# A change to a kernel

A Trainium2 kernel in raw Bass. Each change is traced through the code before it is run; then its result is given, and at the end why.

## The inputs

From the reference program:

~~~python
D_MODEL = 1024
BATCH = 1
SEQ = 512
DEPTH = 1
CHUNK = 64
POOL_WIDTH = D_MODEL // 2
POOL_GROUPS = 4
POOL_GROUP_DIM = POOL_WIDTH // POOL_GROUPS
POOL_WINDOWS = (2, 4, 8, 16)
CONV_WIDTH = D_MODEL // 2
CONV_K = 31
D_FF = 4 * D_MODEL
IN_COLS = POOL_WIDTH + 2 * CONV_WIDTH + 2 * D_MODEL
EPS = 1e-6
NSA_HEADS = 8
NSA_KV_GROUPS = 2
NSA_HPG = NSA_HEADS // NSA_KV_GROUPS
NSA_HEAD_DIM = 64
N_NSA_BRANCH = 3
CMP_LEN = 32
CMP_STRIDE = 16
CMP_HIDDEN = 128
SLC_LEN = 64
SLC_TOPK = 16
WINDOW = 512
Q_BLOCK = 128
FORCE_SCORE = 1.0e4
GLA_HEADS = 4
GLA_DK = 64
GLA_DV = 128
GLA_GATE_RANK = 16
GLA_GATE_TAU = 16.0
GLA_CHUNK = 64
ROPE_THETA = 500000.0
ROPE_DIM = NSA_HEAD_DIM // 4
D_FF_2 = (8 * D_MODEL + 3 * 256 - 1) // (3 * 256) * 256
NEG_INF = -1e30
NSA_Q_COLS = NSA_HEADS * NSA_HEAD_DIM
NSA_KV_COLS = N_NSA_BRANCH * 2 * NSA_KV_GROUPS * NSA_HEAD_DIM
NSA_GATE_COLS = NSA_HEADS * N_NSA_BRANCH
GLA_QK_COLS = GLA_HEADS * GLA_DK
GLA_V_COLS = GLA_HEADS * GLA_DV
def setup_inputs(seed=0):
    out = dict(first_inputs(seed))
    for name, value in second_inputs(seed + 1).items():
        if name != "x":
            out[name + "_2"] = value
    return out
def setup_inputs(seed=0):
    import zlib
    import numpy as np
    out = dict(_drawn_inputs(seed))
    spreads = {}
    factors = {'conv_b': 2.851,
     'conv_ln_b': 5.95,
     'norm_mix_2': 6.48,
     'cmp_pe_k_2': 8.0,
     'cmp_pe_v_2': 38.038,
     'cmp_k_w1_2': 3.97,
     'cmp_k_w2_2': 4.038,
     'gla_gate_b_2': 5.708,
     'gla_norm_2': 8.0,
     'norm_ffn_2': 17.057}
    for name, (base, spread) in spreads.items():
        noise = np.random.default_rng([zlib.crc32(name.encode()), seed]).standard_normal(out[name].shape)
        drawn = base * np.exp(spread * noise) if base else spread * noise
        out[name] = jnp.asarray(drawn.astype(out[name].dtype))
    for name, factor in factors.items():
        out[name] = (out[name] * factor).astype(out[name].dtype)
    return out
~~~

## The kernel

This version passes the check below. Parts that the changes do not touch are left out, as marked.

~~~python
import itertools
import numpy as np
import concourse.bass as bass
from concourse import mybir
from contextlib import ExitStack
P = 128
T = 512
D = 1024
KT = D // P
TT = T // P
POOL_G = 4
CONV_K = 31
CONV_C = 512
CC = CONV_C // P
EPS = 1e-6
SLAB = 256
HEADS, HD = 8, 64
N_CMP = 31
GLA_H, GLA_DK, GLA_DV = 4, 64, 128
# ... lines 20 to 77 left out
def build(nc, a, out):
# ... lines 79 to 86 left out
    HHI, HLO = at("h_hi", [KT, T], f32r, 16), at("h_lo", [KT, T], f32r, 32)
# ... lines 88 to 93 left out
    INV = {n: at(f"inv{n}", [P], f32, CB + 0.5 * (1 + j)) for j, n in enumerate((1024, 512, 128))}
    PV, CW = at("param_cols", [P], f32, CB + 2), at("conv_cols", [P], f32, CB + 2.5)
    RECIP = at("recip", [POOL_G, 16], f32, CB + 3)
    EPSB = at("eps", [1], f32, CB + 3.25)
# ... lines 98 to 123 left out
    UP = [at(f"u_padded{i}", [16 + T], f32, R1 + (72.5, 84.5)[i]) for i in range(2)]
# ... lines 125 to 135 left out
    MSUM = [at(f"mlp_sums{i}", [3, 4, P], f32, kb) for i, kb in enumerate((80, R1 + 82))]
# ... lines 137 to 148 left out
    G = [nc.alloc_psum_tensor(f"gemm{i}", [P, T], f32) for i in range(4)]
    M = [nc.alloc_psum_tensor(f"misc{i}", [P, T], f32) for i in range(4)]
    ctx = ExitStack()
    sems = {}
    def S(name):
        if name not in sems:
            sems[name] = ctx.enter_context(nc.semaphore(name))
        return sems[name]
    raw_ready = [S(f"raw_ready{i}") for i in range(RING)]
# ... lines 158 to 164 stand in the diff
    N_UP, FIRST7 = 16, 4
    MLP_PHASES = []
    for u in range(N_UP):
        MLP_PHASES.append((f"up{u}", 1, 2 if u < FIRST7 else 0))
# ... lines 169 to 171 left out
    PH, s_at, b_at = {}, 0, 0
# ... lines 173 to 176 left out
        PH[name] = (s_at, n, b_at, bps)
        s_at, b_at = s_at + n, b_at + n * bps
    N_SLABS = s_at
    BLOCKS_BEFORE = []
# ... lines 181 to 187 stand in the diff
            return S(f"up_raw_ready{EARLY[s]}"), 16 * PIECES[s]
        if in_mlp(s):
            return mlp_raw_ready((s - ML) % 3), MLP_RAW_BASE[(s - ML) % 3] + 32 * ((s - ML) // 3 + 1)
        return raw_ready[SLOT[s]], ring_pieces(SLOT[s], s) + (32 * len(range(2, N_ML, 3)) if s >= ML and SLOT[s] == 0 else 0)
# ... lines 192 to 197 left out
    def evac_at(m, i=0, per=0):
        return evac[m % 4], m // 4 + 2 + i * (per // 4)
# ... lines 200 to 215 left out
    def raw_of(s):
        return EARLY_RAW[EARLY[s]] if s in EARLY else MRAW[(s - ML) % 3] if in_mlp(s) else RAW[SLOT[s]]
    def hi_of(s):
        return EARLY_HI[EARLY[s]] if s in EARLY else MHI[(s - ML) % 2] if in_mlp(s) else WHI[SLOT[s]]
    def lo_of(s):
        return EARLY_LO[EARLY[s]] if s in EARLY else MLO[(s - ML) % 3] if in_mlp(s) else WLO[SLOT[s]]
# ... lines 222 to 226 left out
    UP_JOINS = 9
# ... lines 228 to 246 left out
    w_in, w_po, w_co, w_o = (tiles(a[n][0]) for n in ("w_in", "w_pool_out", "w_conv_out", "w_o"))
# ... lines 248 to 258 left out
    RG = at("gla_gate", [GLA_H, T], f32, R1 + 24)
# ... lines 260 to 279 left out
    OBHI, OBLO = at("ob_hi", [4, T], f32r, R1 + 40), at("ob_lo", [4, T], f32r, R1 + 48)
# ... lines 281 to 283 left out
    VBD = at("v_cmp_blocks", [2, 4 * HD], f32, R1 + 82)
    W2 = [at(f"cmp_w2_{i}", [HD], f32, CB + 6 + 0.25 * i) for i in range(2)]
    HT, HX = at("cmp_tanh", [P], f32, R1 + 64.5), at("cmp_hidden", [P], f32, R1 + 65)
# ... lines 287 to 294 left out
    OAHI, OALO = at("oa_hi", [4, T], f32r, R1 + 66), at("oa_lo", [4, T], f32r, R1 + 56)
    AHI, ALO = at("ffn_in_hi", [8, 4, T // 2], f32r, R1), at("ffn_in_lo", [8, 4, T // 2], f32r, R1 + 32)
    ASUM = at("ffn_in_sums", [4, 4, T // 2], f32, R1 + 48)
    FRAW = [at(f"ffn_raw{i}", [KT, SLAB], f32, kb) for i, kb in enumerate((R1 + 64, 48, 64))]
    FLO_ = [at(f"ffn_lo{i}", [KT, SLAB], f32r, kb) for i, kb in enumerate((R1 + 64, 48, 64))]
    FHI_ = [at(f"ffn_hi{i}", [KT, SLAB], f32r, kb) for i, kb in enumerate((56, 72))]
# ... lines 301 to 303 left out
    XGN, FUP = at("x_gained_pair", [2, T], f32, R1 + 72), at("ffn_up", [2, T], f32, R1 + 84)
    FGATE = at("ffn_gate", [2, T], f32, SB + 4)
# ... lines 306 to 328 left out
    SIDE = [slice(0, HALF), slice(HALF, T)]
# ... lines 330 to 336 stand in the diff
    UP7 = N_UP - FIRST7
    PRODUCTS_0, JOINED_0, COPIED_0, SUMMED_0, PARTS_0, GAINED_0 = 7 * UP7, UP_JOINS * UP7, UP7, 3 * UP7, 4, KT
    PART_OF = {1: 1, 7: 1, 5: 2, 6: 2, 4: 2, 2: 3, 3: 3}
    LEFT_OF = {1: 0, 2: 2, 4: 3, 5: 4, 6: 5, 7: 6, 3: 7}
    ORDER = (1, 6, 7, 5, 2, 4, 3)
    U2_AT, U3_AT, U4_AT, C22_AT, C11_AT, C21_AT, C12_AT, SCALED_AT = range(1, 9)
# ... lines 343 to 349 stand in the diff
        return (S("copied"), COPIED_0 + n + 1) if p == 1 else joined_at(n, {6: U2_AT, 7: U3_AT, 5: C22_AT, 2: C11_AT, 4: C21_AT, 3: C12_AT}[p])
# ... lines 351 to 357 left out
        before = ring_pieces(n - 1, SF - 1) if n else 32 * (1 + len(range(1, N_ML, 3)))
# ... lines 359 to 365 left out
    def _(sp):
        for t in range(TT):
            sp.dma_start(XTOK[:, t, :], a["x"][0, t * P:(t + 1) * P, :]).then_inc(S(f"x_loaded{t}"), 16)
        def load(s, pieces):
# ... lines 370 to 399 left out
        def halves(s, w, k0, c0, kts=KT):
            h, raw = kts // 2, raw_of(s)
            return [(raw[:, 0:h, :], w[:, k0:k0 + h, c0:c0 + SLAB]),
                    (raw[:, h:kts, :], w[:, k0 + h:k0 + kts, c0:c0 + SLAB])]
        def run(name, w, k0=0, c0=0, kts=KT):
            s0, n = PH[name][0:2]
            for j in range(n):
# ... lines 407 to 414 stand in the diff
                                 (CMPM32[:], a["c_cmp_mask"].rearrange("p (t n) -> p t n", n=32)),
                                 *[(W2G[16 * r:16 * r + 16, :], a["gla_gate_w2_2"][0]) for r in range(4)]]:
                    sp.dma_start(dst, src).then_inc(S("consts_loaded"), 16)
                sp.dma_start(POOLW[:], a["pool_w"][0].rearrange("g c d -> c g d")).then_inc(S("pool_w_loaded"), 16)
# ... lines 419 to 428 left out
        for name, n, _ in MLP_PHASES:
            for j in range(n):
                s = PH[name][0] + j
                if name == "down_end":
                    if j == 3:
                        raw = raw_of(PH["small"][0])
# ... lines 435 to 443 left out
        s0 = PH["small"][0]
# ... lines 445 to 452 left out
        s0 = PH["merge_b"][0]
# ... lines 454 to 467 left out
        s0 = PH["branch2"][0]
# ... lines 469 to 506 left out
    def _(pe):
        def gemm(s, m, kts, col0, hi, lo, ready=None):
# ... lines 509 to 517 left out
            mm.then_inc(S("block_full"), 1)
        def slab(s, hi, lo, kts=range(KT), ready=None):
            pe.wait_ge(S("lo_done"), s + 1)
            for b in range(2):
                gemm(s, BLOCKS_BEFORE[s] + b, kts, P * b, hi, lo, ready if b == 0 else None)
        def h(t):
# ... lines 524 to 556 stand in the diff
            return mm
# ... lines 558 to 571 left out
                x_transpose(t, k)
# ... lines 573 to 586 stand in the diff
            pe.wait_ge(S("pooled_ready"), g + 1)
            nc.tensor.matmul(M[g][:], POOLW[:, g, :], PLD[:, g, :], start=True, stop=True).then_inc(S("mixed"), 1)
        run("in", h(HHI), h(HLO), lo_slab=12, slabs=1)
        s, m = PH["in"][0] + 13, BLOCKS_BEFORE[PH["in"][0] + 13]
        pe.wait_ge(S("lo_done"), s + 1)
# ... lines 592 to 606 left out
        def half_depth(name, j, hi, lo, first=0, count=4):
            s0, _, b0, _ = PH[name]
            pe.wait_ge(S("lo_done"), s0 + j + 1)
            for b in range(first, first + count):
# ... lines 611 to 616 left out
                mm.then_inc(S("block_full"), 1)
        for c in range(CC):
            pe.wait_ge(S("lsq_ready"), c + 1)
# ... lines 620 to 631 stand in the diff
        for j in range(2):
            half_depth("conv_out", j, CHI, CLO)
        hlo = KT
        run("wo", h(HHI), h(HLO), ready=h_ready(hlo), slabs=3)
# ... lines 636 to 799 left out
        s0, _, m0, _ = PH["small"]
# ... lines 801 to 936 left out
        for hd in range(GLA_H):
            pe.wait_ge(S("gla_sq_ready"), hd + 1)
            bank = take(0) if hd == 0 else bank
            nc.tensor.matmul(bank[32 * hd:32 * hd + 32, :], INV[128][:, 0:32], SQH[hd], start=True, stop=True).then_inc(S("gla_mean"), 1)
        gate_block(2)
# ... lines 942 to 948 stand in the diff
# ... lines 949 to 951 left out
# ... lines 952 to 958 stand in the diff
            m, b = BLOCKS_BEFORE[s] + x % 2, x % 2
            if first == 0:
                pe.wait_ge(S("lo_done"), s + 1)
# ... lines 962 to 1077 left out
        s0, _, b0, _ = PH["branch2"]
# ... lines 1079 to 1092 left out
        def product(n, p):
            f_, (_, sums_hi, sums_lo) = SEVENS[n], sums_of(n)
            pe.wait_ge(S("lo_done"), SPLIT_AT[f_] + PART_OF[p])
            earlier = done_at(n, p) - 5
            if earlier >= 0:
                pe.wait_ge(*p_read(earlier // 7, ORDER[earlier % 7]))
            bank, a_ = p_bank(n, p), LEFT_OF[p]
            for pair in range(4):
                hi = right_of(FHI_[f_ % 2], sums_hi, p, pair)
                lo = right_of(FLO_[f_ % 3], sums_lo, p, pair)
                for i, (w_, x) in enumerate(((hi, AHI), (hi, ALO), (lo, AHI))):
                    mm = nc.tensor.matmul(bank[:, 0:HALF], w_, x[:, a_, pair, :], start=pair == 0 and i == 0,
                                          stop=pair == 3 and i == 2)
            mm.then_inc(S("products"), 1)
        def up_block(w, b, between=lambda k: None):
            f_, m = W_SLAB[w] + 1, PH[f"fup{w}"][2] + b
            if b == 0:
                pe.wait_ge(S("lo_done"), SPLIT_AT[f_] + 1)
            pe.wait_ge(evac[m % 4], m // 4 + 1)
            for k in range(KT):
                between(k)
                a_ = 2 * (k % 2)
                for n, (w_, x) in enumerate(((FHI_[f_ % 2], AHI), (FHI_[f_ % 2], ALO), (FLO_[f_ % 3], AHI))):
                    mm = nc.tensor.matmul(G[m % 4][:].rearrange("p (a n) -> p a n", n=HALF), w_[:, k, P * b:P * b + P],
                                          x[:, a_:a_ + 2, k // 2, :], start=k == 0 and n == 0, stop=k == KT - 1 and n == 2)
            mm.then_inc(S("block_full"), 1)
# ... lines 1119 to 1164 left out
        up_block(0, 0, lambda k: spread_rstd(M[1], FFN_ROOT) if k == 3 else None)
        up_block(0, 1)
        product(0, 1)
# ... lines 1168 to 1176 stand in the diff
        last_down(0, 0, 0, 12)
# ... lines 1178 to 1235 left out
    def _(act):
# ... lines 1237 to 1245 left out
        def split_hi(s):
            if s < N_SLABS:
                act.wait_ge(*raw_full(s))
                if in_mlp(s):
                    mlp_hi_space(s)
                elif s in HI_AFTER:
                    act.wait_ge(*mlp_done(HI_AFTER[s]))
                    if HI_AFTER[s] == N_ML - 1:
                        act.wait_ge(S("right_full"), 4)
                elif s in PREV:
                    act.wait_ge(S("block_full"), BLOCKS_BEFORE[PREV[s] + 1])
                nc.scalar.activation(part(hi_of(s), s), part(raw_of(s), s), ACT.Copy).then_inc(S("hi_done"), SLABS_AT[s])
# ... lines 1258 to 1263 left out
        def run(name, evacuate, lo_slab=0, slabs=None):
            s0, n, b0, bps = PH[name]
            n = slabs or n
            s0, b0 = s0 + lo_slab, b0 + lo_slab * bps
            for i in range(n // 2):
                for j in range(2):
                    s = s0 + 2 * i + j + 1
                    if s not in EARLY:
# ... lines 1272 to 1278 stand in the diff
            if t:
# ... lines 1280 to 1282 left out
        root.inc(nc.scalar.activation(ROOT4[:], SUM4[:], ACT.Sqrt, scale=1.0 / D, bias=EPSB[:]))
# ... lines 1284 to 1290 stand in the diff
            act.wait_ge(S("x_transposed"), X_ORDER.index(k) + 1)
            nc.scalar.activation(XT[:, k, :], G[b][:], ACT.Copy).then_inc(evac[b], 1)
        for k in (4, 5, 6):
            act.wait_ge(S("x_transposed"), X_ORDER.index(k) + 1)
# ... lines 1295 to 1332 left out
        nc.scalar.activation(GT[:, 14, :], G[2][:], ACT.Tanh, scale=0.5).then_inc(evac[2], 1)
# ... lines 1334 to 1337 left out
            nc.scalar.activation(PLD[:, c, :], CV[:, c, :], ACT.Square).then_inc(S("lsq_ready"), 1)
# ... lines 1339 to 1345 stand in the diff
            act.wait_ge(S("ln_ready"), c + 1)
            if c >= 2:
                act.wait_ge(S("silu_ready"), c - 1)
            nc.scalar.activation(SQ[c % 2][:], CV[:, c, :], ACT.Tanh, scale=0.5).then_inc(S("ln_tanh"), 1)
# ... lines 1350 to 1361 left out
        s0, _, b0, _ = PH["wo"]
# ... lines 1363 to 1445 left out
        def up_copy(u):
            act.wait_ge(*up_done(u, 1))
            if u > FIRST7:
                act.wait_ge(*up_joined(u - 1, UP_C11))
            nc.scalar.activation(MP1[:], up_bank(u, 1)[:, 0:HALF], ACT.Copy).then_inc(S("copied"), 1)
# ... lines 1451 to 1476 left out
        up_odd_hi(FIRST7)
        up_square(6)
        up_square(7)
# ... lines 1480 to 1490 stand in the diff
            if paired:
# ... lines 1492 to 1501 left out
        s0, _, b0, _ = PH["down_end"]
        small = PH["small"][0]
        for k in range(KT):
            if k in (0, 2, 4):
                split_hi(s0 + k // 2 + 1)
            if k == 4:
                act.wait_ge(*raw_full(small))
                for hi, raw in zip(small_groups(SMW, 0), small_groups(SMRAW, 0)):
                    ins = nc.scalar.activation(hi, raw, ACT.Copy)
# ... lines 1511 to 1547 left out
        s0, _, m0, _ = PH["small"]
        A_, same = nc.scalar.activation, Count(S("scalar_step"))
        def split(j):
            split_hi(s0 + j)
        def copy_out(m, dst, func=ACT.Copy, **kw):
# ... lines 1553 to 1574 left out
        for hd in range(2):
# ... lines 1576 to 1580 left out
        for hd in range(2):
            v_out(hd)
        for hd in range(2):
            copy_mirrored(m0 + 7 + hd, VS[hd])
# ... lines 1585 to 1591 stand in the diff
                same.inc(A_(HS[j][:], HS[j][:], ACT.Abs))
# ... lines 1593 to 1645 left out
        for hd in range(GLA_H):
            A_(OSB[:, hd, :], M[hd][:], ACT.Copy).then_inc(read[hd], 1)
        for hd in range(GLA_H):
            act.wait_ge(read[hd], (13, 12, 12, 12)[hd])
            A_(SQH[hd], OSB[:, hd, :], ACT.Square).then_inc(S("gla_sq_ready"), 1)
        act.wait_ge(S("gla_mean"), GLA_H)
        A_(RS4[:], M[0][:], ACT.Sqrt, bias=EPSB[:]).then_inc(read[0], 1)
        split(14)
        A_(TMP16[:, 0:1], EPSB[:], ACT.Tanh)
        for hd in range(GLA_H):
            act.wait_ge(S("ob_ready"), hd + 1)
# ... lines 1657 to 1664 stand in the diff
# ... lines 1665 to 1719 left out
        s0 = PH["branch2"][0]
# ... lines 1721 to 1731 left out
        s0, _, b0, _ = PH["wout"]
# ... lines 1733 to 1740 left out
        def even_hi(f_):
            hi_space(f_)
            act.wait_ge(S("summed"), SUMMED_0 + 2 * SEVEN_OF[f_] + 1)
            A_(upper(FHI_[f_ % 2], 0), upper(FRAW[f_ % 3], 0), ACT.Copy).then_inc(S("hi_done"), 1)
        def sums_hi(f_):
            act.wait_ge(S("summed"), SUMMED_0 + 2 * SEVEN_OF[f_] + 2)
            sums, sums_h, _ = sums_of(SEVEN_OF[f_])
            A_(sums_h[:], sums[:], ACT.Copy).then_inc(S("hi_done"), 1)
        def odd_hi(f_):
            A_(upper(FHI_[f_ % 2], 1), upper(FRAW[f_ % 3], 1), ACT.Copy).then_inc(S("hi_done"), 1)
        def down_hi(f_):
            if f_ < N_SLABS - SF:
                hi_space(f_)
                act.wait_ge(*ffn_raw_full(f_))
                A_(part(FHI_[f_ % 2], SF + f_), part(FRAW[f_ % 3], SF + f_), ACT.Copy).then_inc(S("hi_done"), 1)
# ... lines 1756 to 1790 left out
        def copy_p1(n):
            act.wait_ge(S("products"), PRODUCTS_0 + done_at(n, 1))
            if n:
# ... lines 1794 to 1806 stand in the diff
            A_(SQ[b][:], FGATE[:, b, :], ACT.Tanh, scale=0.5).then_inc(S("ffn_tanh"), 1)
        odd_hi(2)
# ... lines 1809 to 1833 stand in the diff
                sums_hi(f_ + 3)
                odd_hi(f_ + 3)
        act_hi(N_W - 1, 0)
        act_hi(N_W - 1, 1)
        s0, _, b0, _ = PH["fdown2"]
# ... lines 1839 to 1865 left out
# ... lines 1866 to 1875 stand in the diff
        step = Count(S("vector_step"))
        def split_lo(s):
            if s < N_SLABS:
                dve.wait_ge(S("hi_done"), s + 1)
                V.tensor_tensor(part(lo_of(s), s), part(raw_of(s), s), f(part(hi_of(s), s)), SUB).then_inc(S("lo_done"), SLABS_AT[s])
# ... lines 1881 to 1892 left out
        def run(name, evacuate, lo_slab=0, slabs=None):
            s0, n, b0, bps = PH[name]
            n = slabs or n
            s0, b0 = s0 + lo_slab, b0 + lo_slab * bps
            for i in range(n // 2):
                for j in range(2):
                    s = s0 + j + 1 + 2 * i
                    if s not in EARLY:
                        split_lo(s)
                    for b in range(bps):
                        evacuate(bps * j + b, b0 + bps * j + b, i)
# ... lines 1904 to 1932 left out
            V.tensor_tensor(HLO[:, k, :], HN[:, k, :], f(HHI[:, k, :]), SUB).then_inc(S("hlo_ready"), 1)
# ... lines 1934 to 2025 left out
# ... lines 2026 to 2032 stand in the diff
# ... lines 2033 to 2053 left out
            V.scalar_tensor_tensor(HLO[:, k, :], HS[k % 2][:], 0.5, f(HHI[:, k, :]), MUL, SUB).then_inc(S("hlo_ready"), 1)
# ... lines 2055 to 2076 left out
                        V.scalar_tensor_tensor(HLO[:, k + 4 * i, :], HS[k % 2][:], scale, f(HHI[:, k + 4 * i, :]), MUL, SUB).then_inc(S("hlo_ready"), 1)
        def nothing(j, m, i):
            pass
        s0, _, b0, _ = PH["wo"]
# ... lines 2081 to 2126 left out
            V.tensor_tensor(f_lo(t), FF[t % 2][:], f(f_hi(t)), SUB).then_inc(S("hlo_ready"), 1)
# ... lines 2128 to 2161 left out
        def up_odd_lo(u):
            s = PH[f"up{u}"][0]
            dve.wait_ge(S("hi_done"), s + 1)
            V.tensor_tensor(upper(lo_of(s), 1), upper(raw_of(s), 1), f(upper(hi_of(s), 1)), SUB).then_inc(S("lo_done"), 1)
        def up_join(u, p, dst, added):
            dve.wait_ge(*up_done(u, p))
            V.tensor_tensor(dst, added[:], up_bank(u, p)[:, 0:HALF], ADD).then_inc(S("joined"), 1)
        def up_u2(u):
            dve.wait_ge(*up_copied(u))
            up_join(u, 6, MU2[:], MP1)
        def up_u3(u):
            dve.wait_ge(*up_joined(u, UP_U2))
            up_join(u, 7, MU3[:], MU2)
# ... lines 2175 to 2189 left out
            V.scalar_tensor_tensor(RL[b][:], RL[b][:], 0.0, RSTD[:], MAX, MUL).then_inc(S("joined"), 1)
# ... lines 2191 to 2206 left out
        up_odd_lo(FIRST7)
        up_evac(6)
        up_evac(7)
# ... lines 2210 to 2233 stand in the diff
            if not paired:
# ... lines 2235 to 2248 left out
        s0, _, b0, _ = PH["down_end"]
        small = PH["small"][0]
# ... lines 2251 to 2294 left out
        s0, _, m0, _ = PH["small"]
# ... lines 2296 to 2299 left out
        def scaled_out(m, dst, by=1.0):
# ... lines 2301 to 2309 left out
            V.tensor_tensor(HLO[:, k, :], HN[:, k, :], f(HHI[:, k, :]), SUB).then_inc(S("hlo_ready"), 1)
# ... lines 2311 to 2329 left out
        for j in range(5, 7):
# ... lines 2331 to 2337 stand in the diff
            at_ = n // 2 - 1 if l < LEVELS else P - 1
# ... lines 2339 to 2352 left out
        def pick(l):
            for hd in range(GLA_H):
# ... lines 2355 to 2360 left out
                else:
                    for odd in range(2):
                        mask = (LEVM[:, l, ::-1] if odd else LEVM[:, l, :]).unsqueeze(1).broadcast_to([P, 2, P])
                        ins = V.copy_predicated(chunks(A[:, hd, :])[:, odd:TT:2, :], mask, chunks(M[hd][:])[:, odd:TT:2, :])
# ... lines 2365 to 2399 left out
        def rope(n):
            dst, swapped = (KR[:, n, :], RK[:, n, :]) if n < 2 else (QT[:, n - 2, :], QT[:, n - 2, :])
# ... lines 2402 to 2404 left out
            V.tensor_tensor(dst, swapped, HS[n % 2][:], ADD).then_inc(S("ropes_ready"), 1)
# ... lines 2406 to 2408 left out
        dve.wait_ge(S("rope_loaded"), 32)
# ... lines 2410 to 2416 stand in the diff
        rope(0)
# ... lines 2418 to 2422 left out
        gla_normed(3)
# ... lines 2424 to 2430 stand in the diff
        dve.wait_ge(S("cmp_full"), 1)
# ... lines 2432 to 2434 left out
        for g in range(2):
            for q in range(4):
                ins = V.tensor_scalar(VBD[32 * q:32 * q + 32, g, HD * q:HD * q + HD], M[1][0:32, HD * g:HD * g + HD], 0.5, None, MUL)
        ins.then_inc(read[1], 1)
        for hd in range(GLA_H):
# ... lines 2440 to 2510 left out
        def even_lo(f_):
            dve.wait_ge(S("hi_done"), SPLIT_AT[f_] + 1)
            V.tensor_tensor(upper(FLO_[f_ % 3], 0), upper(FRAW[f_ % 3], 0), f(upper(FHI_[f_ % 2], 0)), SUB).then_inc(S("lo_done"), 1)
        def sums_lo(f_):
            dve.wait_ge(S("hi_done"), SPLIT_AT[f_] + 2)
            sums, sums_h, sums_l = sums_of(SEVEN_OF[f_])
            V.tensor_tensor(sums_l[:], sums[:], f(sums_h[:]), SUB).then_inc(S("lo_done"), 1)
        def odd_lo(f_):
            dve.wait_ge(S("hi_done"), SPLIT_AT[f_] + 3)
            V.tensor_tensor(upper(FLO_[f_ % 3], 1), upper(FRAW[f_ % 3], 1), f(upper(FHI_[f_ % 2], 1)), SUB).then_inc(S("lo_done"), 1)
        def down_lo(f_):
            if f_ < N_SLABS - SF:
                dve.wait_ge(S("hi_done"), SPLIT_AT[f_] + 1)
                V.tensor_tensor(part(FLO_[f_ % 3], SF + f_), part(FRAW[f_ % 3], SF + f_), f(part(FHI_[f_ % 2], SF + f_)), SUB).then_inc(S("lo_done"), 1)
# ... lines 2525 to 2542 left out
        s0, _, b0, _ = PH["wout"]
# ... lines 2544 to 2561 left out
        def join(n, p, out_, added):
# ... lines 2563 to 2569 stand in the diff
        def join_u3(n):
            dve.wait_ge(*joined_at(n, U2_AT))
            join(n, 7, JU3[:], JU2[:])
        def join_u4_c22(n):
            join(n, 5, JU4[:], JU2[:])
            dve.wait_ge(*joined_at(n, U3_AT))
            join(n, 5, joined_into(n)[:, 1, SIDE[1]], JU3[:])
        def join_c11_c21(n):
            join(n, 2, joined_into(n)[:, 0, SIDE[0]], JP1[:])
            join(n, 4, joined_into(n)[:, 0, SIDE[1]], JU3[:])
        def join_c12(n):
# ... lines 2581 to 2606 stand in the diff
            dve.wait_ge(S("fhi_ready"), F2 + tile + 1)
            V.scalar_tensor_tensor(ACTL[:, tile % KT, :], FUP[:, b, :], 0.5, f(ACTH[:, tile % KT, :]), MUL, SUB).then_inc(S("hlo_ready"), 1)
        even_lo(2)
# ... lines 2610 to 2613 left out
        for b in range(2):
            m = PH["fgate0"][2] + b
# ... lines 2616 to 2636 stand in the diff
            odd_lo(f_ + 1)
# ... lines 2638 to 2657 stand in the diff
            if 2 <= w < N_W - 1:
# ... lines 2659 to 2670 left out
        s0, _, b0, _ = PH["fdown2"]
# ... lines 2672 to 2694 left out
    def _(pool):
        Q = nc.gpsimd
        Q.memset(VP[:, :, 0:30], 0.0).then_inc(S("pads_ready"), 1)
        gstep = Count(S("gpsimd_step"))
        def window_sum(g):
            pool.wait_ge(*evac_at(2 * CC + g))
            src = UP[g % 2]
            for l in range(g + 1):
                sh, lo = 1 << l, (2 << l) - 1
                dst = S2[l % 2]
# ... lines 2705 to 2708 left out
                ins = Q.tensor_tensor(dst[:, lo:16 + T], src[:, lo:16 + T], src[:, lo - sh:16 + T - sh], ADD)
                if l < g:
                    gstep.inc(ins)
                else:
                    ins.then_inc(S("window_summed"), 1)
                src = dst
# ... lines 2715 to 2721 stand in the diff
        for g in range(POOL_G):
            window_sum(g)
        def merge_sum(name, base, lo_base):
# ... lines 2725 to 2842 left out
        def merge_split_lo(s):
            pool.wait_ge(S("hi_done"), s + 1)
            pool.wait_ge(S("lo_done"), s)
            for k in range(0, KT, 2):
                ins = Q.tensor_tensor(lo_of(s)[:, k:k + 2, :], raw_of(s)[:, k:k + 2, :], f(hi_of(s)[:, k:k + 2, :]), SUB)
# ... lines 2848 to 2852 left out
        def weight_sums(n):
# ... lines 2854 to 2859 left out
            raw, t = FRAW[f_ % 3], sums_of(n)[0]
# ... lines 2861 to 2865 left out
# ... lines 2866 to 2882 stand in the diff
# ... lines 2883 to 2906 left out
~~~

## The check

Each version is built for the chip and then run in the instruction-level simulator with its race detector on. The run must end, and the outputs must be finite and agree with the reference within bounds. A version can fail by a data race, a semaphore race, a deadlock, NaN or inf, wrong values, a read of memory that it has not written, or a refusal by the build. The simulator fills memory that was never written with NaN and refuses most reads of bytes that still belong to an earlier tile. The race detector takes semaphore waits and drains, with what follows from them, as order. Queue order serves between TensorE's matmuls and transposes, except in the row-tile case below; on another engine it does not order a compute instruction's write after an earlier compute instruction's read, whatever the distance. It also counts as data races, when nothing orders them, two engines on one PSUM bank and 32-partition quadrant, reads included; two matmuls from different row tiles of one tiling mode into one bank and quadrant; and two Pool instructions in which different Q7 cores both read or both write the same 16 partitions, the cores being counted from each operand's start partition. A wait on an engine's compute instruction covers its earlier compute instructions. Most reads of SBUF or PSUM bytes last written under another tensor's name are refused, padding included.

## Change 1, to the kernel above

~~~diff
--- before.py
+++ after.py
@@ -158,7 +158,7 @@
     evac = [S(f"evacuated{i}") for i in range(4)]
     FFN_PHASES = []
     for w in range(11):
-        FFN_PHASES += [(f"fgate{w}", 1, 0 if w else 2), (f"fup{w}", 1, 0 if w else 2)]
+        FFN_PHASES += [(f"fgate{w}", 1, 0 if w else 2), (f"fup{w}", 1, 0 if w > 1 else 2)]
         if 2 <= w < 10:
             FFN_PHASES.append((f"fpart{w}", 1, 4))
     FFN_PHASES += [("fdown2", 3, 2), ("fdown_end", 1, 4)]
@@ -181,7 +181,7 @@
     for s0, n, b0, bps in PH.values():
         BLOCKS_BEFORE += [b0 + j * bps for j in range(n)]
     BLOCKS_BEFORE.append(b_at)
-    PIECES = [4 if PH["nsa"][0] + 3 <= s < PH["nsa"][0] + 5 else 3 if PH["branch2"][0] <= s < PH["branch2"][0] + 4 or s == PH["small"][0] else 2
+    PIECES = [1 if s == 0 else 4 if PH["nsa"][0] + 3 <= s < PH["nsa"][0] + 5 else 3 if PH["branch2"][0] <= s < PH["branch2"][0] + 4 or s == PH["small"][0] else 2
               for s in range(N_SLABS)]
     def raw_full(s):
         if s in EARLY:
@@ -330,7 +330,10 @@
     FFN_ROOT, FFN_RSTD = 5, 3
     SF, N_W = PH["fgate0"][0], 11
     W_SLAB = [PH[f"fgate{w}"][0] - SF for w in range(N_W)]
-    SEVENS = [W_SLAB[w] + n for w in range(1, N_W) for n in range(2)]
+    SEVENS = [W_SLAB[w] + n for w in range(1, N_W) for n in range(2) if w + n != 2 or n == 0]
+    GATE_N, UP_N = [[SEVENS.index(W_SLAB[w] + n) for w in range(2, N_W)] for n in range(2)]
+    GATE_N, UP_N = [None, 0] + GATE_N, [None, None] + UP_N
+    JOINS_TO = [sum(7 if x in UP_N else 8 for x in range(n)) for n in range(len(SEVENS))]
     SEVEN_OF = {f_: n for n, f_ in enumerate(SEVENS)}
     SPLIT_AT = [SF + sum(3 if x in SEVEN_OF else 1 for x in range(f_)) for f_ in range(N_SLABS - SF + 1)]
     TILE_HI_AT, SUMS_HI_AT = (5, 6, 7, 8, 10, 11, 13, 14), (9, 12, 15, 16)
@@ -343,7 +346,7 @@
     def done_at(n, p):
         return 7 * n + ORDER.index(p) + 1
     def joined_at(n, x):
-        return S("joined"), JOINED_0 + 8 * ((n + 1) // 2) + 7 * (n // 2) + x
+        return S("joined"), JOINED_0 + JOINS_TO[n] + x
     def p_bank(n, p):
         return M[(done_at(n, p) - 1) % 4]
     def p_read(n, p):
@@ -407,8 +410,12 @@
                 load(s0 + j, halves(s0 + j, w, k0, c0 + SLAB * j, kts))
         for c in range(CC):
             raw = raw_of(c)
-            load(c, [(raw[:, :, 0:P], w_in[:, :, 512 + c * P:512 + (c + 1) * P]),
-                     (raw[:, :, P:SLAB], w_in[:, :, 1024 + c * P:1024 + (c + 1) * P])])
+            sides = [(raw[:, :, 0:P], w_in[:, :, 512 + c * P:512 + (c + 1) * P]),
+                     (raw[:, :, P:SLAB], w_in[:, :, 1024 + c * P:1024 + (c + 1) * P])]
+            if c == 0:
+                dst, src = sides.pop(0)
+                sp.dma_start(dst, src).then_inc(S("first_side"), 16)
+            load(c, sides)
             if c == 1:
                 for dst, src in [(RECIP[:], a["c_recip"].rearrange("p (g n) -> p g n", n=16)),
                                  (CAUS32[:], a["c_causal"]),
@@ -524,33 +531,45 @@
             return lambda n: t[:, n, :]
         def h_ready(base):
             return lambda n: pe.wait_ge(S("hlo_ready"), base + n + 1)
-        def first_slab(s, blocks, hi_base, lo_base):
-            m = BLOCKS_BEFORE[s]
-            pe.wait_ge(S("hi_done"), s + 1)
-            for b in range(blocks):
-                pe.wait_ge(evac[(m + b) % 4], (m + b) // 4 + 1)
-            for w in (hi_of, lo_of):
+        def first_slab():
+            def lows(k):
+                pe.wait_ge(*((S("first_lo"), k + 1) if k < KT - 1 else (S("lo_done"), 1)))
+                for b in range(2):
+                    nc.tensor.matmul(G[b][:], lo_of(0)[:, k, P * b:P * b + P], HHI[:, k, :], start=False, stop=False)
+            for k in range(KT):
+                pe.wait_ge(S("hhi_ready"), k + 1)
+                for b in range(2):
+                    if k == 0:
+                        pe.wait_ge(evac[b], 1)
+                        pe.wait_ge(*((S("hi_done"), 1) if b else (S("first_hi"), 1)))
+                    nc.tensor.matmul(G[b][:], hi_of(0)[:, k, P * b:P * b + P], HHI[:, k, :], start=k == 0, stop=False)
+                if k:
+                    lows(k - 1)
+            lows(KT - 1)
+            for k in range(KT):
+                pe.wait_ge(S("hlo_ready"), k + 1)
+                for b in range(2):
+                    mm = nc.tensor.matmul(G[b][:], hi_of(0)[:, k, P * b:P * b + P], HLO[:, k, :], start=False, stop=k == KT - 1)
+                    if k == KT - 1:
+                        mm.then_inc(S("block_full"), 1)
+        def second_slab():
+            pe.wait_ge(S("hi_done"), 2)
+            for b in range(2):
+                pe.wait_ge(evac[2 + b], 1)
+            for w, x in ((hi_of, HHI), (hi_of, HLO), (lo_of, HHI)):
                 if w is lo_of:
-                    pe.wait_ge(S("lo_done"), s + 1)
-                for k in range(KT):
-                    pe.wait_ge(S("hhi_ready"), hi_base + k + 1)
-                    for b in range(blocks):
-                        nc.tensor.matmul(G[(m + b) % 4][:], w(s)[:, k, P * b:P * b + P], HHI[:, k, :],
-                                         start=k == 0 and w is hi_of, stop=False)
-            for b in range(blocks):
-                for k in range(KT):
-                    pe.wait_ge(S("hlo_ready"), lo_base + k + 1)
-                    mm = nc.tensor.matmul(G[(m + b) % 4][:], hi_of(s)[:, k, P * b:P * b + P], HLO[:, k, :],
-                                          start=False, stop=k == KT - 1)
-                mm.then_inc(S("block_full"), 1)
-        def run(name, hi, lo, kts=range(KT), ready=None, lo_slab=0, slabs=None, new_h=None):
+                    pe.wait_ge(S("lo_done"), 2)
+                for b in range(2):
+                    for k in range(KT):
+                        mm = nc.tensor.matmul(G[2 + b][:], w(1)[:, k, P * b:P * b + P], x[:, k, :],
+                                              start=k == 0 and w is hi_of and x is HHI, stop=k == KT - 1 and w is lo_of)
+                    if w is lo_of:
+                        mm.then_inc(S("block_full"), 1)
+        def run(name, hi, lo, kts=range(KT), ready=None, lo_slab=0, slabs=None):
             s0, n, _, _ = PH[name]
             n = slabs or n
             for s in range(s0 + lo_slab, s0 + lo_slab + n):
-                if new_h and s == s0 + lo_slab:
-                    first_slab(s, 2, *new_h)
-                else:
-                    slab(s, hi, lo, kts, ready)
+                slab(s, hi, lo, kts, ready)
         def mean_rows(src, start, stop, bank=M[0]):
             for j in range(TT):
                 mm = nc.tensor.matmul(bank[32 * j:32 * j + 32, 0:P], INV[1024][:, 0:32], src[:, j * P:(j + 1) * P], start=start, stop=stop)
@@ -573,14 +592,15 @@
         pe.wait_ge(S("entry_made"), 2)
         for t in range(TT):
             x_transpose(t, KT - 1)
-        pe.wait_ge(S("inv_ready"), 1)
+        pe.wait_ge(S("fills_ready"), 2)
         pe.wait_ge(S("cols_ready"), 1)
         pe.wait_ge(S("entry_made"), 3)
         nc.tensor.matmul(M[0][:], INV[D][:], DIAG[:].rearrange("p t n -> p (t n)"), start=True, stop=True).then_inc(S("mean_ready"), 1)
-        run("in", h(HHI), h(HLO), slabs=1, new_h=(0, 0))
+        first_slab()
         pe.wait_ge(S("x_upper"), 3)
         nc.tensor.transpose(M[1][:, 0:CONV_K * CC], SETUP[0:CONV_K * CC, 2, :], SETUP[0:CONV_K * CC, 0, 0:CONV_K * CC]).then_inc(S("rows_transposed"), 1)
-        run("in", h(HHI), h(HLO), lo_slab=1, slabs=5)
+        second_slab()
+        run("in", h(HHI), h(HLO), lo_slab=2, slabs=4)
         run("in", h(HHI), h(HLO), lo_slab=6, slabs=6)
         pe.wait_ge(S("pool_w_loaded"), 16)
         for g in range(POOL_G):
@@ -620,12 +640,12 @@
             for j in range(TT):
                 mm = nc.tensor.matmul(M[2][32 * j:32 * j + 32, 0:P], INV[512][:, 0:32], PLD[:, c, j * P:(j + 1) * P],
                                       start=c == 0, stop=c == CC - 1)
-        mm.then_inc(S("ln_var"), 1)
+        mm.then_inc(S("ln_full"), 1)
         half_depth("pool_out", 0, PHI, PLO, 0, 1)
         pe.wait_ge(S("ln_inverted"), 1)
         for j in range(TT):
             mm = nc.tensor.matmul(M[1][:, j * P:(j + 1) * P], SEL[:, j:j + 1].broadcast_to([P, P]), RSTDR[:], start=True, stop=True)
-        mm.then_inc(S("ln_spread"), 1)
+        mm.then_inc(S("ln_full"), 1)
         half_depth("pool_out", 0, PHI, PLO, 1, 3)
         half_depth("pool_out", 1, PHI, PLO)
         pe.wait_ge(S("clo_ready"), CC)
@@ -942,7 +962,7 @@
         pe.wait_ge(S("gla_rstd"), 1)
         for hd in range(GLA_H):
             nc.tensor.matmul(take((hd + 1) % 4)[:], ONE32[32 * hd:32 * hd + 32, :], RS4[32 * hd:32 * hd + 32, :],
-                             start=True, stop=True).then_inc(S("gla_rstd_full"), 1)
+                             start=True, stop=True).then_inc(S("late_full"), 1)
         gate_block(3)
         pe.wait_ge(*evac_at(BLOCKS_BEFORE[s0 + 11] + 1))
         gate_block(4)
@@ -952,7 +972,7 @@
         for j in range(16):
             for kv in range(2):
                 mm = nc.tensor.matmul(bank[64 * kv:64 * kv + 64, 0:P], ZP[:, kv, j, :], W1[kv][:, j, :], start=j == 0, stop=j == 15)
-        mm.then_inc(S("hidden_full"), 1)
+        mm.then_inc(S("late_full"), 1)
         gate_block(5)
         def gate_part(x, first, last):
             s = s0 + 12 + x // 2
@@ -1168,9 +1188,13 @@
         pe.wait_ge(S("mlp_rstd"), FFN_RSTD)
         pe.wait_ge(S("ffn_sums_split"), PARTS_0 + 4)
         for w in range(1, N_W):
-            for n in (2 * w - 2, 2 * w - 1):
-                for p in ORDER[1 if n == 0 else 0:]:
-                    product(n, p)
+            for n in (GATE_N[w], UP_N[w]):
+                if n is None:
+                    up_block(1, 0)
+                    up_block(1, 1)
+                else:
+                    for p in ORDER[1 if n == 0 else 0:]:
+                        product(n, p)
             if 2 <= w < N_W - 1:
                 for b in range(4):
                     down_block(w, b)
@@ -1272,7 +1296,7 @@
                         split_hi(s)
                     for b in range(bps):
                         evacuate(bps * j + b, b0 + bps * j + b, i)
-        act.wait_ge(S("eps_ready"), 1)
+        act.wait_ge(S("fills_ready"), 1)
         nc.scalar.activation(TMP16[:, 0:1], EPSB[:], ACT.Sqrt)
         for t in range(TT):
             act.wait_ge(S(f"x_loaded{t}"), 16)
@@ -1284,7 +1308,10 @@
         for k in (0, 1):
             act.wait_ge(S("x_transposed"), X_ORDER.index(k) + 1)
             nc.scalar.activation(XT[:, k, :], G[k][:], ACT.Copy).then_inc(evac[k], 1)
-        split_hi(0)
+        act.wait_ge(S("first_side"), 16)
+        nc.scalar.activation(hi_of(0)[:, :, 0:P], raw_of(0)[:, :, 0:P], ACT.Copy).then_inc(S("first_hi"), 1)
+        act.wait_ge(*raw_full(0))
+        nc.scalar.activation(hi_of(0)[:, :, P:SLAB], raw_of(0)[:, :, P:SLAB], ACT.Copy).then_inc(S("hi_done"), 1)
         h_hi(0)
         split_hi(1)
         for k, b in ((7, 2), (3, 3)):
@@ -1339,7 +1366,7 @@
         full(27)
         nc.scalar.activation(GT[:, 15, :], G[3][:], ACT.Tanh, scale=0.5).then_inc(evac[3], 1)
         nc.scalar.activation(TMP16[:, 0:1], EPSB[:], ACT.Sqrt)
-        act.wait_ge(S("ln_var"), 1)
+        act.wait_ge(S("ln_full"), 1)
         nc.scalar.activation(ROOTR[:], M[2][:, 0:P], ACT.Sqrt, bias=EPSB[:]).then_inc(S("ln_rows_out"), 1)
         split_hi(15)
         for c in range(CC):
@@ -1480,11 +1507,14 @@
         for u in range(FIRST7, N_UP):
             s = PH[f"up{u}"][0]
             paired, closed = s + 1 in UP_AT, s - 1 in UP_AT
+            if u == FIRST7:
+                up_copy(u)
             if paired:
                 up_even_hi(u + 1)
             else:
                 split_hi(s + 1)
-            up_copy(u)
+            if u > FIRST7:
+                up_copy(u)
             if closed:
                 up_square(2 * u - 2)
                 up_square(2 * u - 1)
@@ -1585,7 +1615,7 @@
         split(6)
         def r_out(hd):
             full(m0 + 9 + hd)
-            A_(RG[:, hd, :], G[(m0 + 9 + hd) % 4][:], ACT.Tanh, scale=0.5).then_inc(S("r_tanh"), 1)
+            A_(RG[:, hd, :], G[(m0 + 9 + hd) % 4][:], ACT.Tanh, scale=0.5).then_inc(S("branch_tanh"), 1)
         def level(l):
             for j in range(2):
                 act.wait_ge(S("dd_ready"), 2 * l + j + 1)
@@ -1657,8 +1687,8 @@
             A_(OBHI[:, hd, :], OSB[:, hd, :], ACT.Copy, scale=0.5).then_inc(S("ob_hi_ready"), 1)
             gate_out(hd)
         split(15)
-        act.wait_ge(S("hidden_full"), 1)
-        A_(HT[:], M[2][:, 0:P], ACT.Tanh, scale=0.5).then_inc(S("hidden_tanh"), 1)
+        act.wait_ge(S("late_full"), GLA_H + 1)
+        A_(HT[:], M[2][:, 0:P], ACT.Tanh, scale=0.5).then_inc(S("branch_tanh"), 1)
         act.wait_ge(S("hidden_T"), 1)
         A_(HXT[:].rearrange("p k n -> p (k n)"), M[3][:, 0:P], ACT.Copy).then_inc(read[3], 1)
         act.wait_ge(S("ob_lo_ready"), 4)
@@ -1794,13 +1824,13 @@
                 act.wait_ge(*joined_at(n - 1, C11_AT))
             A_(JP1[:], p_bank(n, 1)[:, 0:HALF], ACT.Copy).then_inc(S("copied"), 1)
         def gate_tanh(w, b):
-            act.wait_ge(*joined_at(2 * w - 2, SCALED_AT))
+            act.wait_ge(*joined_at(GATE_N[w], SCALED_AT))
             A_(SQ[b][:], FGATE[:, b, :], ACT.Tanh, scale=0.5).then_inc(S("ffn_tanh"), 1)
         def act_hi(w, b):
-            if w:
-                act.wait_ge(S("ffn_gated"), 2 * w - 1 + b)
+            if w >= 2:
+                act.wait_ge(S("ffn_gated"), 2 * w - 3 + b)
             else:
-                act.wait_ge(*evac_at(PH["fup0"][2] + b))
+                act.wait_ge(*evac_at(PH[f"fup{w}"][2] + b))
             A_(ACTH[:, (2 * w + b) % KT, :], FUP[:, b, :], ACT.Copy, scale=0.5).then_inc(S("fhi_ready"), 1)
         for b in range(2):
             act.wait_ge(*evac_at(PH["fgate0"][2] + b))
@@ -1809,25 +1839,29 @@
         act_hi(0, 0)
         for w in range(1, N_W):
             f_ = W_SLAB[w]
+            if w == 1:
+                copy_p1(GATE_N[w])
+                act_hi(0, 1)
+                down_hi(f_ + 1)
+                even_hi(f_ + 2)
+                gate_tanh(w, 0)
+                gate_tanh(w, 1)
+                sums_hi(f_ + 2)
+                odd_hi(f_ + 2)
+                act_hi(1, 0)
+                continue
             even_hi(f_ + 1)
-            copy_p1(2 * w - 2)
-            if w <= 2:
-                if w == 2:
-                    act_hi(w - 1, 0)
-                act_hi(w - 1, 1)
+            copy_p1(GATE_N[w])
+            if w == 2:
+                act_hi(1, 1)
             sums_hi(f_ + 1)
             odd_hi(f_ + 1)
-            if f_ + 2 in SEVEN_OF:
-                even_hi(f_ + 2)
-            else:
+            if w < N_W - 1:
                 down_hi(f_ + 2)
-            copy_p1(2 * w - 1)
+            copy_p1(UP_N[w])
             gate_tanh(w, 0)
             gate_tanh(w, 1)
-            if f_ + 2 in SEVEN_OF:
-                sums_hi(f_ + 2)
-                odd_hi(f_ + 2)
-            elif w < N_W - 1:
+            if w < N_W - 1:
                 even_hi(f_ + 3)
                 act_hi(w, 0)
                 act_hi(w, 1)
@@ -1866,10 +1900,10 @@
     @block.vector
     def _(dve):
         V = nc.vector
-        V.memset(EPSB[:], EPS).then_inc(S("eps_ready"), 1)
+        V.memset(EPSB[:], EPS).then_inc(S("fills_ready"), 1)
         for n in (128, 512):
             V.memset(INV[n][:], 1.0 / n)
-        V.memset(INV[1024][:], 1.0 / 1024).then_inc(S("inv_ready"), 1)
+        V.memset(INV[1024][:], 1.0 / 1024).then_inc(S("fills_ready"), 1)
         for q in range(TT):
             for j in range(TT):
                 V.memset(SEL[32 * q:32 * q + 32, j:j + 1], 1.0 / 32 if q == j else 0.0)
@@ -2026,7 +2060,7 @@
         V.reciprocal(RSTDR[:], ROOTR[:]).then_inc(S("ln_inverted"), 1)
         dve.wait_ge(S("centred"), CC)
         dve.wait_ge(S("lsq_ready"), CC)
-        dve.wait_ge(S("ln_spread"), 1)
+        dve.wait_ge(S("ln_full"), 2)
         for c in range(CC):
             step.inc(V.tensor_tensor(CV[:, c, :], CV[:, c, :], M[1][:], MUL))
         for c in range(CC):
@@ -2210,24 +2244,31 @@
         for u in range(FIRST7, N_UP):
             s = PH[f"up{u}"][0]
             paired, closed = s + 1 in UP_AT, s - 1 in UP_AT
+            if u == FIRST7:
+                up_u2(u)
+                up_u3(u)
             if paired:
                 up_even_lo(u + 1)
             else:
                 split_lo(s + 1)
-            up_u2(u)
+            if u > FIRST7:
+                up_u2(u)
             if paired and not closed:
                 up_sums_lo(u + 1)
-            up_u3(u)
+            if u > FIRST7:
+                up_u3(u)
             if closed:
                 up_lo_of(2 * u - 2)
                 up_lo_of(2 * u - 1)
             up_u4_c22(u)
             if paired and closed:
                 up_sums_lo(u + 1)
-            if paired:
+            if paired and not closed:
                 up_odd_lo(u + 1)
             up_c11(u)
             up_c21(u)
+            if paired and closed:
+                up_odd_lo(u + 1)
             up_relu(u, 0)
             up_c12(u)
             up_relu(u, 1)
@@ -2331,7 +2372,7 @@
             split(j)
         def r_gate(hd):
             m = m0 + 9 + hd
-            dve.wait_ge(S("r_tanh"), hd + 1)
+            dve.wait_ge(S("branch_tanh"), hd + 1)
             V.scalar_tensor_tensor(RG[:, hd, :], RG[:, hd, :], 1.0, G[m % 4][:], ADD, MUL).then_inc(evac[m % 4], 1)
         def distance(l):
             n = P >> l if l < LEVELS else P
@@ -2410,7 +2451,7 @@
         dve.wait_ge(S("swapped"), 16 * 8)
         def gla_normed(hd):
             b = (hd + 1) % 4
-            dve.wait_ge(S("gla_rstd_full"), hd + 1)
+            dve.wait_ge(S("late_full"), hd + 1)
             V.scalar_tensor_tensor(OSB[:, hd, :], OSB[:, hd, :], col("gla_norm_2"), M[b][:], MUL, MUL).then_inc(read[b], 1)
             dve.wait_ge(read[b], (15, 13, 13, 13)[b])
             V.tensor_tensor(OSB[:, hd, :], OSB[:, hd, :], RG[:, hd, :], MUL).then_inc(S("ob_ready"), 1)
@@ -2424,7 +2465,7 @@
         rope(2)
         rope(3)
         split(15)
-        dve.wait_ge(S("hidden_tanh"), 1)
+        dve.wait_ge(S("branch_tanh"), GLA_H + 1)
         V.scalar_tensor_tensor(HX[:], HT[:], 1.0, M[2][:, 0:P], ADD, MUL).then_inc(read[2], 1)
         rope(4)
         rope(5)
@@ -2563,7 +2604,7 @@
             dve.wait_ge(S("products"), PRODUCTS_0 + done_at(n, p))
             V.tensor_tensor(out_, added, p_bank(n, p)[:, 0:HALF], ADD).then_inc(S("joined"), 1)
         def joined_into(n):
-            return FUP if n % 2 else FGATE
+            return FUP if n in UP_N else FGATE
         def join_u2(n):
             dve.wait_ge(S("copied"), COPIED_0 + n + 1)
             join(n, 6, JU2[:], JP1[:])
@@ -2581,26 +2622,26 @@
             dve.wait_ge(*joined_at(n, U4_AT))
             join(n, 3, joined_into(n)[:, 1, SIDE[0]], JU4[:])
         def scale(w):
-            dve.wait_ge(*joined_at(2 * w - 2, C12_AT))
+            dve.wait_ge(*joined_at(GATE_N[w], C12_AT))
             for b in range(2):
                 ins = V.tensor_tensor(FGATE[:, b, :], FGATE[:, b, :], RSTD[:], MUL)
             ins.then_inc(S("joined"), 1)
-        def first_silu(b):
-            dve.wait_ge(S("ffn_tanh"), b + 1)
+        def first_silu(w, b):
+            dve.wait_ge(S("ffn_tanh"), 2 * w + b + 1)
             step.inc(V.scalar_tensor_tensor(FGATE[:, b, :], SQ[b][:], 1.0, FGATE[:, b, :], ADD, MUL))
             step.wait(dve)
             step.inc(V.tensor_tensor(FGATE[:, b, :], FGATE[:, b, :], RSTD[:], MUL))
         def silu(w, b):
             dve.wait_ge(S("ffn_tanh"), 2 * w + b + 1)
             V.scalar_tensor_tensor(FGATE[:, b, :], SQ[b][:], 1.0, FGATE[:, b, :], ADD, MUL).then_inc(S("gate_silu"), 1)
-        def first_gated(b):
-            m = PH["fup0"][2] + b
+        def first_gated(w, b):
+            m = PH[f"fup{w}"][2] + b
             full(m)
             step.wait(dve)
             V.tensor_tensor(FUP[:, b, :], FGATE[:, b, :], G[m % 4][:], MUL).then_inc(evac[m % 4], 1)
         def gated(w, b):
-            dve.wait_ge(S("gate_normed"), 2 * w - 1 + b)
-            dve.wait_ge(*joined_at(2 * w - 1, (C21_AT, C12_AT)[b]))
+            dve.wait_ge(S("gate_normed"), 2 * w - 3 + b)
+            dve.wait_ge(*joined_at(UP_N[w], (C21_AT, C12_AT)[b]))
             V.tensor_tensor(FUP[:, b, :], FGATE[:, b, :], FUP[:, b, :], MUL).then_inc(S("ffn_gated"), 1)
         def act_lo(w, b):
             tile = 2 * w + b
@@ -2616,21 +2657,37 @@
             full(m)
             V.tensor_tensor(FGATE[:, b, :], G[m % 4][:], RSTD[:], MUL).then_inc(evac[m % 4], 1)
         input_sums_lo(3)
-        first_silu(0)
-        first_silu(1)
+        first_silu(0, 0)
+        first_silu(0, 1)
         odd_lo(2)
-        first_gated(0)
+        first_gated(0, 0)
         for w in range(1, N_W):
-            f_, gate, up = W_SLAB[w], 2 * w - 2, 2 * w - 1
+            f_, gate, up = W_SLAB[w], GATE_N[w], UP_N[w]
             if w == 1:
-                first_gated(1)
+                first_gated(0, 1)
                 act_lo(0, 0)
+                join_u2(gate)
+                act_lo(0, 1)
+                join_u3(gate)
+                down_lo(f_ + 1)
+                join_u4_c22(gate)
+                join_c11_c21(gate)
+                join_c12(gate)
+                scale(w)
+                even_lo(f_ + 2)
+                first_silu(w, 0)
+                first_silu(w, 1)
+                sums_lo(f_ + 2)
+                first_gated(w, 0)
+                odd_lo(f_ + 2)
+                continue
+            if w == 2:
+                first_gated(1, 1)
+                act_lo(1, 0)
             even_lo(f_ + 1)
             join_u2(gate)
             if w == 2:
-                act_lo(1, 0)
-            if w <= 2:
-                act_lo(w - 1, 1)
+                act_lo(1, 1)
             join_u3(gate)
             sums_lo(f_ + 1)
             join_u4_c22(gate)
@@ -2638,20 +2695,14 @@
             join_c11_c21(gate)
             join_c12(gate)
             scale(w)
-            if f_ + 2 in SEVEN_OF:
-                even_lo(f_ + 2)
-            else:
+            if w < N_W - 1:
                 down_lo(f_ + 2)
             join_u2(up)
             join_u3(up)
             silu(w, 0)
             silu(w, 1)
             join_u4_c22(up)
-            if f_ + 2 in SEVEN_OF:
-                sums_lo(f_ + 2)
             join_c11_c21(up)
-            if f_ + 2 in SEVEN_OF:
-                odd_lo(f_ + 2)
             join_c12(up)
             gated(w, 0)
             gated(w, 1)
@@ -2715,7 +2766,7 @@
         pool.wait_ge(S("hi_done"), 1)
         for k in range(KT):
             ins = Q.tensor_tensor(lo_of(0)[:, k, :], raw_of(0)[:, k, :], f(hi_of(0)[:, k, :]), SUB)
-        ins.then_inc(S("lo_done"), 1)
+            ins.then_inc(S("first_lo") if k < KT - 1 else S("lo_done"), 1)
         pool.wait_ge(S("hlo_ready"), KT)
         for i in range(2):
             Q.memset(UP[i][:, 0:16], 0.0).then_inc(S("pads_ready"), 1)
@@ -2866,17 +2917,16 @@
             gstep.wait(pool)
             Q.tensor_tensor(t[:, 2, :, :], b21, t[:, 1, :, :], SUB).then_inc(S("summed"), 1)
         def norm_gate(w, b):
-            pool.wait_ge(S("gate_silu"), 2 * w - 1 + b)
+            pool.wait_ge(S("gate_silu"), 2 * w - 3 + b)
             Q.tensor_tensor(FGATE[:, b, :], FGATE[:, b, :], RSTD[:], MUL).then_inc(S("gate_normed"), 1)
         weight_sums(0)
-        for w in range(1, N_W):
-            weight_sums(2 * w - 1)
-            if W_SLAB[w] + 2 in SEVEN_OF:
-                weight_sums(2 * w)
+        weight_sums(1)
+        for w in range(2, N_W):
+            weight_sums(UP_N[w])
             for b in range(2):
                 norm_gate(w, b)
-            if w < N_W - 1 and W_SLAB[w] + 2 not in SEVEN_OF:
-                weight_sums(2 * w)
+            if w < N_W - 1:
+                weight_sums(GATE_N[w + 1])
         add_squares(3, 6, lambda j: (S("ysq_ready"), 2 * KT + j + 1))
         for b in range(2):
             pool.wait_ge(S("end_squared"), b + 1)
~~~

### Trace

1. The hunks in diff order.
 - `fup1` gets 2 blocks in the G banks.
 - `PIECES[0]` becomes 1.
 - `SEVENS` drops one entry; `GATE_N`, `UP_N` and `JOINS_TO` are new, and `joined_at` uses `JOINS_TO`.
 - SP counts the first half of slab 0 on `first_side`.
 - PE `first_slab` is rewritten, `second_slab` added.
 - `eps_ready`/`inv_ready` merge into `fills_ready`; `ln_var`/`ln_spread` into `ln_full`; `gla_rstd_full`/`hidden_full` into `late_full`; `r_tanh`/`hidden_tanh` into `branch_tanh`.
 - The PE FFN loop runs `up_block(1, 0)` and `up_block(1, 1)`.
 - ACT splits slab 0 in two; the MLP's first seven is reordered on ACT and DVE.
 - The FFN loops on ACT, DVE and Pool are re-indexed, with new guards `if w < N_W - 1` around `down_hi`/`down_lo`.
 - Pool's lo of slab 0 counts per k on `first_lo`.

2. Merged semaphores. `fills_ready` is raised only by DVE: EPSB gives 1, INV[1024] gives 2; ACT waits 1, PE waits 2. `ln_full` and `late_full` are raised only by PE, whose matmuls complete in program order as the Trainium skill's TensorE page states. The counts are 1, 2 and 1..4, 5. `branch_tanh` is raised only by ACT: 1..4, then 5. Each wait names one increment, so these close.

3. Slab 0. ACT waits `first_side` 16, writes columns 0:128 and raises `first_hi`; then it waits `raw_full(0)`, which with one piece is presumably 16 (`ring_pieces` is left out), and raises `hi_done` to 1. Pool waits `hi_done` 1, and raises `first_lo` 1..7 for k = 0..6 and `lo_done` for k = 7. On PE, b = 0 waits `first_hi`, b = 1 waits `hi_done`; `lows(k)` waits `first_lo` k+1, `lows(7)` waits `lo_done` 1.
 Could a bank be started twice? `start` holds only at k = 0 in the hi pass, once each for G[0] and G[1]; `stop` comes with the last HLO product. `second_slab` starts G[2] and G[3] once each after `evac[2]` and `evac[3]` reach 1. All HHI and HLO waits were taken by `first_slab` on the same queue.

4. MLP first seven. ACT's `up_copy(FIRST7)` and DVE's `up_u2`, `up_u3` move before the next slab's split. They need only the products of `FIRST7`, whose odd split (`up_odd_hi`, `up_odd_lo`) precedes the loop. Moving `up_odd_lo` after `up_c21` delays only the next slab. No cycle appears in the printed lines.

5. FFN indices. The phases give W_SLAB = 0, 2, 4, 7, 10, ..., 25, 28; f = 3 is `fup1`, f = 6, 9, ..., 27 are the fparts, f = 30, 31, 32 are `fdown2`, and f = 33 is `fdown_end`. SEVENS = 2, 4, 5, 7, 8, ..., 28, 29, 19 entries. GATE_N = None, 0, 1, 3, ..., 17; UP_N = None, None, 2, 4, ..., 18. JOINS_TO = 0, 8, 16, 23, .... A gate gives 7 joins plus `scale`, an up gives 7, so the numbers agree. SPLIT_AT relative to SF: f = 2 at 2, f = 3 at 5, f = 4 at 6, f = 5 at 9.

6. Trip w = 1. ACT: `copy_p1(0)`, `act_hi(0, 1)`, `down_hi(3)`, `even_hi(4)`, two tanh, `sums_hi(4)`, `odd_hi(4)`, `act_hi(1, 0)`. DVE: `first_gated(0, 1)`, `act_lo(0, 0)`, `join_u2(0)`, `act_lo(0, 1)`, `join_u3(0)`, `down_lo(3)`, the other joins, `scale`, and so on. `hi_done` and `lo_done` both advance 3, 4 even, 4 sums, 4 odd, as SPLIT_AT says.
 Does `join_u4_c22` overwrite FGATE while `first_gated(0, 1)` still reads it? DVE waits `joined_at(0, U3_AT)` before that write, and the join it waits on follows `first_gated`; closed.
 FUP[0] is rewritten by `first_gated(1, 0)` after `act_lo(0, 0)`, which waited `fhi_ready` and is itself covered by the `joined` waits. `ffn_tanh` 3 and 4 match `2 * w + b + 1`.

7. Trip w = 2. `gate_silu`, `gate_normed` and `ffn_gated` now begin here: `2 * w - 3 + b` = 1, 2. `even_hi(5)` needs pool's `summed` +5, from `weight_sums(UP_N[2] = 2)`, the third call; present. `down_hi(6)` and `down_lo(6)` run since 2 < 10. `even_hi(7)` follows. The cadence holds through w = 9: `down_hi(27)`, then `even_hi(28)`.

8. Last trip, w = 10, f_ = 28. The removed ACT lines were `if f_ + 2 in SEVEN_OF: even_hi(f_ + 2)`, `else: down_hi(f_ + 2)`. Here f_ + 2 = 30 is not a seven, so the old trip ran `down_hi(30)`; the inner bound `f_ < N_SLABS - SF` is 30 < 34 and lets it through. The old DVE likewise ran `down_lo(30)`. The new lines are `if w < N_W - 1:` with `down_hi(f_ + 2)` and `down_lo(f_ + 2)`: 10 < 10 is false, so neither runs.
 Is slab 30 split elsewhere? The tails after both loops (`PH["fdown2"]`) are partly left out but unchanged. In the passing version the loop already split slab 30 once. A second split there would have put `hi_done` and `lo_done` one ahead, and since FRAW and FLO_ share addresses it would have taken lo for raw. So the tails begin with slab 31, and nothing now splits slab 30.

9. Consequence. After `odd_hi(29)` the count `hi_done` stands at SPLIT_AT[30]. ACT's `down_hi(31)` brings it to SPLIT_AT[30] + 1 = SPLIT_AT[31]. DVE's `down_lo(31)` waits `hi_done` SPLIT_AT[31] + 1, one more than that. The next increment is `down_hi(32)`, whose `hi_space(32)` (body left out) guards FHI_[0], the slot of slab 30, so it presumably waits for PE to finish slab 30. PE needs `lo_done` SPLIT_AT[30] + 1 for slab 30, and DVE is stopped before raising it. All three wait on each other.
 Even if that guard let ACT go on, `hi_done` would end one short, and DVE's split of slab 33 would wait on an increment that never comes. The shortage does not depend on the schedule.

10. Remaining places. The `fup1` blocks shift later m by 2; printed users take `m % 4` and `m // 4`, consistent with the rotation. Pool ends at `weight_sums(18)`: w = 10 calls `UP_N[10]` and skips the next gate, which is right.

11. Weighing. The entry, the merged semaphores and the w = 1 rearrangement hold on the printed lines. The lost split of slab 30 at w = 10 leaves `hi_done` and `lo_done` one short for good, on every schedule. The forecast is a run that stops in the final down projection, with PE, DVE and ACT waiting.

Verdict before the run: it deadlocks (chance of passing: 5 in 100).

### Result

The version deadlocked.

~~~text
DeadlockException: Deadlock detected!
simulate(): machine quiescent with 17 timeline(s) still parked — deadlock:
  core 0 I-11534: parked on SemWait { wait: SyncWait { sync_type: semaphore, id: 103, ant_name: Some("evacuated1"), wait_mode: sem_ge_imm, wait_value: Some(56), wait_reg: None }, receive_overhead_ns: 4 }
  core 0 I-14646: parked on SemWait { wait: SyncWait { sync_type: semaphore, id: 140, ant_name: Some("hi_done"), wait_mode: sem_ge_imm, wait_value: Some(152), wait_reg: None }, receive_overhead_ns: 7 }
  core 0 I-15313: parked on SemWait { wait: SyncWait { sync_type: semaphore, id: 168, ant_name: Some("ysq_ready"), wait_mode: sem_ge_imm, wait_value: Some(17), wait_reg: None }, receive_overhead_ns: 8 }
[cut]
~~~

## Trying a fix

Steps 8 and 9 found it. The Pool wait `ysq_ready` 17 lies past its FFN loop, and `hi_done` 152 likely is DVE's wait for slab 31. Slab 30 needs both splits restored in the last trip; no other guard of that kind is wrong.

~~~diff
--- before.py
+++ after.py
@@ -1857,6 +1857,5 @@
             sums_hi(f_ + 1)
             odd_hi(f_ + 1)
-            if w < N_W - 1:
-                down_hi(f_ + 2)
+            down_hi(f_ + 2)
             copy_p1(UP_N[w])
             gate_tanh(w, 0)
@@ -2696,6 +2695,5 @@
             join_c12(gate)
             scale(w)
-            if w < N_W - 1:
-                down_lo(f_ + 2)
+            down_lo(f_ + 2)
             join_u2(up)
             join_u3(up)
~~~

For every w from 2 on, `f_ + 2` is a plain slab, 30 in the last trip. ACT and DVE then raise `hi_done` and `lo_done` once each between slabs 29 and 31, in the order the passing kernel used, so the tail counts agree again. Trips 2 to 9 are unchanged. The remaining risk is a wrong value from the w = 1 rearrangement that the deadlock hid; the printed waits there appear to close. Chance of passing: 85 in 100.

The patched version passed the check.

The pass confirms that restoring `down_hi(30)` and `down_lo(30)` is enough for this check; the patched version was not run on a chip. It does not show which slab's split waited for `hi_done` 152, which stays a guess at left-out lines. The patch cures the fault and gives up no part of the change but the two guards. Both edits were run together, so neither is proven alone. The printed code shows no further place to mend.

## Why change 1 failed

The rule comes from the code: a wait for an absolute count that the remaining increments cannot reach never ends. Before the change, the `else` branches on ACT and DVE, which took any slab outside `SEVEN_OF`, protected these lines in the last trip. A chip would hang as well; the Trainium skill's hang page lists unsatisfiable semaphore waits first among causes (not run).

The trace in hindsight. The forecast was right, and step 8 decided it. Its inference that the tails begin with slab 31 rests on left-out lines; the repair and its pass support it. Step 9's cycle through `hi_space(32)` also rests on a left-out body: the printed part of the message shows `hi_done` short, but no `lo_done` wait. Step 3's piece count was a guess on the left-out `ring_pieces`; the patched version keeps those lines. Steps 5 to 7 recount correctly.

To carry over. When a loop's if/else over slab kinds is collapsed into one guard, run the last trip under both versions and check that every slab still gets its split, since the later absolute `hi_done` and `lo_done` waits count it.
